# A change to a kernel

A Trainium2 kernel in raw Bass. Each change is traced through the code before it is run; then its result is given, and at the end why.

## The inputs

From the reference program:

~~~python
D_MODEL = 2048
BATCH = 1
SEQ = 256
DEPTH = 1
PLE_DIM = 256
MIX_WIDTH = D_MODEL
HG_KEY = 128
HG_VAL = 128
HG_WIDTH = MIX_WIDTH // 2
HG_HEADS = HG_WIDTH // HG_KEY
ATT_HEAD_DIM = 128
ATT_WIDTH = MIX_WIDTH - HG_WIDTH
ATT_HEADS = ATT_WIDTH // ATT_HEAD_DIM
DILATED_BRANCHES = ((128, 1), (512, 4), (2048, 16))
ATT_BLOCK = 128
CHUNK = 64
D_FF = 5632
CONV_WIDTH = 3
EPS = 1e-6
IN_SIZES = (HG_WIDTH, HG_WIDTH, HG_WIDTH, HG_WIDTH, ATT_WIDTH, ATT_WIDTH, ATT_WIDTH)
IN_COLS = sum(IN_SIZES)
MEM_LEN = 256
HEAD_DIM = 128
N_CONV_GROUPS = 4
CONV_W = N_CONV_GROUPS * HEAD_DIM
CONV_K = 31
N_FOX_HEADS = 8
FOX_W = N_FOX_HEADS * HEAD_DIM
N_MEM_HEADS = 4
MEM_W = N_MEM_HEADS * HEAD_DIM
MIX_W = CONV_W + FOX_W + MEM_W
Q_BLOCK = 128
FORGET_BIAS_INIT = 2.0
D_IN = 3 * CONV_W + 4 * FOX_W + N_FOX_HEADS + 2 * MEM_W
_drawn_inputs = setup_inputs
def setup_inputs(seed=0):
    out = dict(first_inputs(seed))
    for name, value in second_inputs(seed + 1).items():
        if name != "x":
            out[name + "_2"] = value
    return out
def setup_inputs(seed=0):
    import zlib
    import numpy as np
    out = dict(_drawn_inputs(seed))
    spreads = {}
    factors = {'conv_b': 3.489,
     'mem_2': 3.391,
     'norm_g_2': 4.972,
     'mem_norm_g_2': 8.0,
     'b_f_2': 64.0,
     'conv_b_2': 39.043,
     'conv_ln_g_2': 42.152,
     'conv_ln_b_2': 171.871,
     'w_mem_kv_2': 3.228}
    for name, (base, spread) in spreads.items():
        noise = np.random.default_rng([zlib.crc32(name.encode()), seed]).standard_normal(out[name].shape)
        drawn = base * np.exp(spread * noise) if base else spread * noise
        out[name] = __import__('jax').numpy.asarray(drawn.astype(out[name].dtype))
    for name, factor in factors.items():
        out[name] = (out[name] * factor).astype(out[name].dtype)
    return out
~~~

## The kernel

This version passes the check below. Parts that the changes do not touch are left out, as marked.

~~~python
from contextlib import ExitStack
import numpy as np
import concourse.bass as bass
from concourse import mybir
F32 = mybir.dt.float32
F32R = mybir.dt.float32r
BF16 = mybir.dt.bfloat16
U8 = mybir.dt.uint8
ALU = mybir.AluOpType
ACT = mybir.ActivationFunctionType
AX_X = mybir.AxisListType.X
P = 128
T = 256
D = 2048
KT = D // P
# ... lines 16 to 23 left out
NS = 4
# ... lines 25 to 35 left out
G_OUT, U_OUT = 60, 60
# ... lines 37 to 44 left out
G_MEM, U_MEM = 290, 232
G_CG, U_CG = 298, 240
G_PW = 302
G_OUT2, U_OUT2 = 303, 244
FOX_GROUP = 4
FOX_CELLS = FOX_GROUP * P
FOX_BLOCKS = 3
# ... lines 52 to 57 stand in the diff
    at = 0
    for name, n in (("lb", HEADS), ("hgrn_norm", HEADS), ("ln_mix_post", KT), ("ln_ffn_pre", KT),
                    ("conv", 4 * 2 * FT), ("ln_ffn_post", KT), ("norm_g_2", KT), ("mem_norm_g_2", KT),
                    ("taps", GROUPS * TAPS), ("conv_b_2", GROUPS), ("conv_ln_g", GROUPS), ("conv_ln_b", GROUPS),
                    ("final_g", KT)):
        V[name] = at
        at += n
# ... lines 65 to 79 left out
def build(nc, a, out):
    with ExitStack() as ctx:
        def sem(name):
            return ctx.enter_context(nc.semaphore(name))
# ... lines 84 to 113 left out
        cols = sb("cols", [P, 32])
        dummy = sb("dummy", [P, 8])
        x_col = dummy[:, 4:6]
# ... lines 117 to 119 left out
        mult = sb("mult", [P, 3 * P], BF16)
# ... lines 121 to 129 left out
        KB = 1024
# ... lines 131 to 134 left out
        xs_mix = big[:, 0:KT, :]
# ... lines 136 to 227 left out
        y_parts = (slice(0, 4), slice(4, 8), slice(8, 10), slice(10, 12), slice(12, 14), slice(14, 16))
        h4 = over("h4", a_at, 0, [P, TILES_OUT, T])
        token_sum = over("token_sum", a_at, 12 * KB, [P, TOKEN_CELLS])
        token_sq = over("token_sq", a_at, 14 * KB, [P, TOKEN_CELLS])
        o_out = over("o_out", a_at, 16 * KB, [P, 2, D])
        token_gain = over("token_gain", big_at, 80 * KB, [P, TOKEN_CELLS])
        token_rest = over("token_rest", big_at, 82 * KB, [P, TOKEN_CELLS])
        token_gained = over("token_gained", big_at, 84 * KB, [P, 2, TOKEN_CELLS])
        assert at[0] <= nc.sbuf_top, at[0] - nc.sbuf_top
        ps = ctx.enter_context(nc.psum_tensor("ps", [P, 2, 2 * T], F32))
        ps_lev = ctx.enter_context(nc.psum_tensor("ps_lev", [P, 2, 2, T], F32))
        ps_sc = ctx.enter_context(nc.psum_tensor("ps_sc", [P, 2 * T], F32))
        ps_t = ctx.enter_context(nc.psum_tensor("ps_t", [P, 2 * T], F32))
        bank_a = ctx.enter_context(nc.psum_tensor("bank_a", [P, 2 * T], F32))
        ps_a, ps_cross = bank_a[:, 0:T], bank_a[:, T:T + P]
        bank_b = ctx.enter_context(nc.psum_tensor("bank_b", [P, 2 * T], F32))
        ps_b = bank_b[:, 0:T]
# ... lines 245 to 253 stand in the diff
            if name not in S:
                S[name] = sem(name)
# ... lines 256 to 267 stand in the diff
            return s(kind), n
        steps = {name: (kind, n * count) for kind, count, names in (
            ("square_added", KT, ("mixed_acc", "y_acc", "h3_acc", "h4_acc")),
            ("gain_put", KT, ("mixed_gain", "y_gain", "h4_gain")),
            ("residual_made", QUARTERS, ("h1_made", "h2_made")),
            ("tile_high", KT, ("xs_mem_hi", "xs_u_hi")),
            ("quarter_squared", QUARTERS, ("x_squared", "h1_sq")),
        ) for n, name in enumerate(names)}
# ... lines 276 to 279 left out
        w_hi, w_lo, w_used = sem("w_hi"), sem("w_lo"), sem("w_used")
        part_made, small_ready, out_free = sem("part_made"), sem("small_ready"), sem("out_free")
# ... lines 282 to 285 left out
        def output_made(eng, g, o, last, before):
            eng.wait_ge(*((w_used, g + 1) if o == last else (part_made, before + o + 1)))
        block = ctx.enter_context(nc.Block())
        def x_part(c):
            return slice(KT + c * KT * T // QUARTERS if c else 0, KT + (c + 1) * KT * T // QUARTERS)
        def x_pair(n):
            return slice(KT + 2 * n * T if n else 0, KT + 2 * (n + 1) * T)
# ... lines 293 to 300 left out
        def split_of(k):
            return next(n for n, (k0, k1) in enumerate(SPLITS) if k0 <= k < k1)
        def landings(i, per, start, j):
            return i * (16 * per // NS) + 16 * ((start + j) // NS + 1)
        def by_tile(t, first, tile, m, inner=1):
            return bass.AP(t.tensor, t.offset + first, [t.ap[0], (tile, 2), (2 * m, P // (2 * m)), (inner, m)])
        def key_half(t, m):
            return by_tile(t, 0, P + m, m)
        def query_half(t, m, width=P):
# ... lines 310 to 315 stand in the diff
            return G_FOX + gr * FOX_GROUP * (1 + FOX_BLOCKS)
        def fox_block(i):
            return fox_values_block(i // FOX_GROUP) + FOX_GROUP + FOX_BLOCKS * (i % FOX_GROUP)
        def fox_output(i):
            return U_FOX + FOX_BLOCKS * i
        def column(name, i, n=1):
            return vec[:, bass.ds(V[name] + i, n)]
        @block.sync
        def _(sp):
            def load(g, source, slot):
                if not (isinstance(g, int) and g <= FIRST):
                    sp.wait_ge(w_used, g - (NS - 1))
                width = source.shape[-1]
                sp.dma_start(stage[:, slot, 0:width], source).then_inc(w_landed[slot], 16)
            def load_run(start, count, source):
                n = count // NS
                with sp.Fori(0, n) as i:
# ... lines 333 to 336 left out
            def constant(dst, name, done="consts_in"):
                full = tuple(slice(None) for _ in dst.shape)
                sp.dma_start(dst[full], a[name]).then_inc(s(done), 16)
            for n, (k0, k1) in enumerate(CHUNKS):
                sp.dma_start(three[:, k0:k1, :, :], a["w_three"][:, k0:k1, :, :]).then_inc(chunk_landed(n), 16)
            load(3, a["w_a"][3 - FIRST], 3)
            load(4, a["w_a"][4 - FIRST], 0)
            sp.dma_start(vec[:, :], a["vec"]).then_inc(s("consts_in"), 16)
# ... lines 345 to 351 left out
            load_run(2 * NS, G_OUT - 2 * NS, a["w_a"][2 * NS - FIRST:G_OUT - FIRST])
            load_run(G_OUT, NS, a["w_a"][G_OUT - FIRST:G_OUT + NS - FIRST])
            sp.wait_ge(s("mix_done"), HEADS)
            for c in range(2 * QUARTERS):
                load(G_OUT + NS + c, a["w_a"][G_OUT + NS + c - FIRST], (G_OUT + NS + c) % NS)
                if c >= QUARTERS:
                    part = x_part(c - QUARTERS)
                    sp.dma_start(x_in[:, part], a["xT"][:, part]).then_inc(s("later_in"), 16)
            load_run(G_OUT + 3 * NS, G_UP - G_OUT - 3 * NS, a["w_a"][G_OUT + 3 * NS - FIRST:G_UP - FIRST])
            load_run(G_UP, NS, a["w_a"][G_UP - FIRST:G_UP + NS - FIRST])
            sp.dma_start(mem_again[:, :, :], a["memT"]).then_inc(s("later_in"), 16)
            load_run(G_UP + NS, G_DOWN - G_UP - NS, a["w_a"][G_UP + NS - FIRST:G_DOWN - FIRST])
            load_run(G_DOWN, 4, a["w_down"][0:4])
            sp.wait_ge(w_used, G_DOWN)
            sp.dma_start(p_raw[:, :, :], a["pT"]).then_inc(s("side_in"), 16)
# ... lines 367 to 369 left out
            sp.wait_ge(w_hi, G_PG + 1)
            sp.dma_start(ahead[:, :], a["w_b"][G_AHEAD - G_PE]).then_inc(w_landed[G_AHEAD % NS], 16)
            load_run(G_AHEAD + 1, G_CONV + 3 - G_AHEAD, a["w_b"][G_AHEAD + 1 - G_PE:])
            sp.wait_ge(s("h3_ready"), KT)
            sp.dma_start(bias_fox, a["bias_fox"]).then_inc(s("fox_in"), 16)
            sp.dma_start(wfg[:, :, :], a["wfg"]).then_inc(s("fox_in"), 16)
            load_run(G_CONV + 4, G_FOX + 1 - G_CONV, a["w_b"][G_CONV + 4 - G_PE:])
            sp.wait_ge(*event("c_ready"))
            sp.dma_start(a["c_rows"], cc[:, :]).then_inc(s("fox_in"), 16)
            load(G_FOX + 5, a["w_b"][G_FOX + 5 - G_PE], (G_FOX + 5) % NS)
            sp.wait_ge(s("fox_in"), 3 * 16)
            sp.dma_start(c_wide[:, :, :], a["c_rows"].rearrange("(o h) t -> o h t", o=1).to_broadcast([P, HEADS, T])).then_inc(s("fox_in"), 16)
            load_run(G_FOX + 6, G_OUT2 + NS - G_FOX - 6, a["w_b"][G_FOX + 6 - G_PE:G_OUT2 + NS - G_PE])
            sp.dma_start(token_gain[:, :], a["g_tail"].to_broadcast([P, TOKEN_CELLS])).then_inc(s("side_in"), 16)
            load_run(G_OUT2 + NS, N_BLOCKS - G_OUT2 - NS, a["w_b"][G_OUT2 + NS - G_PE:])
            features = slice(0, TILES_OUT * P)
            sp.wait_ge(*event("out_0"))
# ... lines 387 to 400 stand in the diff
            chain = Chain(act, scalar_step)
            link = chain.link
            def ahead_hi():
                act.wait_ge(w_landed[G_AHEAD % NS], landings(0, NS, G_AHEAD, 0))
                act.wait_ge(w_used, G_AHEAD - NS + 1)
                act.activation(whi[:, G_AHEAD % NS, :], ahead[:, :], ACT.Copy).then_inc(w_hi, 1)
            def hi(start, i, per, j, cells=KT):
                slot = (start + j) % NS
                act.wait_ge(w_landed[slot], landings(i, per, start, j))
                act.activation(whi[:, slot, 0:cells * P], stage[:, slot, 0:cells * P], ACT.Copy).then_inc(w_hi, 1)
            def hi_in_halves(g):
                slot = g % NS
                act.wait_ge(w_landed[slot], landings(0, NS, g, 0))
                act.activation(whi[:, slot, 0:BW // 2], stage[:, slot, 0:BW // 2], ACT.Copy).then_inc(s("part_hi"), 1)
                act.activation(whi[:, slot, BW // 2:], stage[:, slot, BW // 2:], ACT.Copy).then_inc(w_hi, 1)
            def evac(u, b, ahead=0, bank=None, blocks=1):
                act.wait_ge(w_used, u + ahead + 1)
                act.wait_ge(out_free, u + 1)
                act.activation(small[:, b, :], (ps[:, b, :] if bank is None else bank)[:, T:2 * T], ACT.Copy).then_inc(small_ready, blocks)
            def inverse_root(t, waits, done, tables=True):
# ... lines 421 to 424 left out
                act.activation(t, t, ACT.Exp, scale=-0.5).then_inc(done, 1)
            def root_tables():
                act.preload_act_table_set("natural_log_exp_and_others")
            def norm(t, name, sums):
                act.wait_ge(*event(name + "_summed"))
                link(act.activation(t, sums, ACT.Ln, scale=1.0 / D, bias=eps[:, 0:1]))
                act.activation(t, t, ACT.Exp, scale=-0.5).then_inc(event(name + "_norm")[0], 1)
            def split_hi(dst, src, done, scale=1.0):
                act.activation(dst, src, ACT.Copy, scale=scale).then_inc(step(done, 0)[0] if done in steps else s(done), 1)
# ... lines 434 to 436 left out
            act.wait_ge(out_free, FIRST)
            act.activation(dummy[:, 1:2], dummy[:, 0:1], ACT.Copy).then_inc(small_ready, FIRST)
# ... lines 439 to 442 left out
            def x_tile_hi(c):
                await_x(act, c)
                act.activation(act_a[:, c, 0:T], h[:, c, :], ACT.Copy, scale=x_gain[:, c:c + 1]).then_inc(s("xs_x_hi"), 1)
            act.wait_ge(s("xg"), WHOLE)
            act.activation(act_a[:, quarter(0), 0:T], xg[:, :, :], ACT.Copy).then_inc(s("xs_x_hi"), 1)
            squared(0)
            for k0, k1 in SPLITS:
# ... lines 450 to 453 left out
                act.activation(three_hi[:, k0:k1, :, :], three[:, k0:k1, :, :], ACT.Copy).then_inc(s("part_hi"), 1)
# ... lines 455 to 457 left out
            act.activation(whi[:, 3, BW // 2:], stage[:, 3, BW // 2:], ACT.Copy).then_inc(s("part_hi"), 1)
            act.activation(whi[:, 3, 0:BW // 2], stage[:, 3, 0:BW // 2], ACT.Copy).then_inc(w_hi, FIRST + 1)
# ... lines 460 to 466 left out
            def attention_turned(n):
                wait(act, "p_turned", n + 1)
                act.activation(pT[:, :], ps_t[:, 0:3 * P], ACT.Copy).then_inc(s("pT_ready"), 1)
            def attention_out(n):
                wait(act, "att_out", n + 1)
                for half, order in ((slice(0, P), slice(0, P)), (slice(P, T), slice(T - 1, P - 1, -1))):
                    act.activation(xs_mix[:, bass.ds(HEADS + n, 1), half], ps_b[:, order].unsqueeze(1), ACT.Copy).then_inc(s("att_hi"), 1)
            def recurrence_out(n):
                wait(act, "o_done", 2 * n + 2)
                act.activation(xs_mix[:, bass.ds(n, 1), 0:T], osb[:, :].unsqueeze(1), ACT.Copy).then_inc(s("o_hi"), 1)
            def tanh(e, x, lin, done, i, scale=1.0):
                wait(act, lin, i + 1)
                act.activation(e[:, :], x[:, :], ACT.Tanh, scale=scale).then_inc(s(done), 1)
            def turned(dst, ready):
                act.wait_ge(s(ready), 1)
                act.activation(dst, ps_t[:, 0:T].rearrange("p (a b) -> p a b", a=2), ACT.Copy).then_inc(s("values_kept"), 1)
            def values_kept(i, u):
                act.wait_ge(w_used, u + 5 + 1)
                wait(act, "hg_out", i)
                wait(act, "att_out", i)
                for t in range(2):
                    act.activation(values[:, t, :, :], ps_t[:, t * T:(t + 1) * T].rearrange("p (a b) -> p a b", a=2), ACT.Copy,
                                   scale=x_col[:, t:t + 1]).then_inc(s("values_kept"), 1)
            def attention_exp(i):
                wait(act, "att_max", i + 1)
                act.activation(sm[:, 0:P], sm[:, 0:P], ACT.Exp, bias=cols[:, 2:3]).then_inc(s("att_exp"), 1)
                act.activation(sm[:, P:3 * P], sm[:, P:3 * P], ACT.Exp, bias=cols[:, 3:4]).then_inc(s("att_exp"), 1)
            def cross(i):
                wait(act, "lev_ready", i * 5 + 5)
                act.activation(sT[:, P:2 * P], ps_cross, ACT.Copy).then_inc(s("cross_ready"), 1)
# ... lines 497 to 500 left out
            def first_head():
# ... lines 502 to 512 left out
                act.activation(x_col[:, :], ps_t[:, T:2 * T:P], ACT.Copy).then_inc(event("x_col")[0], 1)
# ... lines 514 to 518 left out
            def second_head():
# ... lines 520 to 525 left out
                act.activation(ones_r[:, :], ones[:, :], ACT.Copy).then_inc(event("ones_rounded")[0], 1)
# ... lines 527 to 542 left out
                act.wait_ge(*event("x_col"))
# ... lines 544 to 718 left out
            def split_h3(k):
                act.wait_ge(s("h3_ready"), k + 1)
                act.activation(act_a[:, bass.ds(k, 1), 0:T], h[:, bass.ds(k, 1), :], ACT.Copy,
                               scale=column("norm_g_2", k)).then_inc(s("xs_n_hi"), 1)
            def gate_blocks(i, first=False):
                for j in range(4):
# ... lines 725 to 732 left out
                    act.wait_ge(out_free, U_PG + k + 3)
# ... lines 734 to 741 left out
            for n in range(GROUPS):
# ... lines 743 to 750 left out
                if n == GROUPS - 1:
                    root_tables()
                    act.wait_ge(*event("z_abs"))
                    act.activation(z1[:, :], z1[:, :], ACT.Exp, scale=-1.0).then_inc(event("z_exp")[0], 1)
                    act.wait_ge(*event("z_exp"))
                    act.activation(z1[:, :], z1[:, :], ACT.Ln, bias=1.0).then_inc(event("z_ln")[0], 1)
                act.wait_ge(s("cv_lin"), n + 1)
                act.activation(ce[:, :], cx[:, 1, :], ACT.Tanh, scale=0.5).then_inc(s("cv_sig"), 1)
                if n == 0:
                    hi(G_CONV, 0, 0, 4)
            def fox_turned(n):
                wait(act, "fp_turned", n + 1)
                act.activation(fpT[:, 0:3 * P], ps_t[:, 0:3 * P], ACT.Copy).then_inc(s("fpT_ready"), 1)
            def fox_out(n):
                wait(act, "fo_done", n + 1)
                act.activation(xs_y[:, bass.ds(GROUPS + n, 1), 0:T], fo[:, :].unsqueeze(1), ACT.Copy).then_inc(s("fo_hi"), 1)
# ... lines 767 to 773 left out
            def tap_products(i, j):
# ... lines 775 to 777 left out
                for k in range(GROUPS):
                    act.activation(made[:, k:k + 1, :], upad[:, k:k + 1, bass.ds(4 * i + j, T)], ACT.Copy,
                                   scale=tap_column(4 * i + j, k)).then_inc(s("product_made"), 1)
# ... lines 781 to 794 left out
            def fox_values_kept(gr):
                act.wait_ge(w_used, fox_values_block(gr) + FOX_GROUP)
                wait(act, "fo_ready", gr * FOX_GROUP)
                act.wait_ge(*event("rcol_ready"))
                for t in range(2):
                    act.activation(fvfour[:, t, :], wide_banks[t], ACT.Copy, scale=cols[:, 28 + t:29 + t]).then_inc(s("fvtok_ready"), 1)
            def fox_head(i, before=None):
# ... lines 802 to 817 left out
                act.activation(fge[:, :], fgx[:, :], ACT.Tanh, scale=0.5).then_inc(s("fg_tanh"), 1)
                wait(act, "fox_max", i + 1)
                act.activation(fs[:, 0:P], fs[:, 0:P], ACT.Exp, bias=cols[:, 10:11], accum_out=cols[:, 12:13]).then_inc(s("fox_exp"), 1)
                act.activation(fs[:, P:3 * P], fs[:, P:3 * P], ACT.Exp, bias=cols[:, 11:12], accum_out=cols[:, 13:14]).then_inc(s("fox_exp"), 1)
# ... lines 822 to 826 left out
            def memory_turned(n):
                act.wait_ge(s("mp_turned"), n + 1)
                act.activation(fpT[:, :], ps_t[:, :], ACT.Copy).then_inc(s("mpT_ready"), 1)
            def memory_out(n):
                act.wait_ge(s("mo_done"), n + 1)
                act.activation(xs_y[:, GROUPS + HEADS + n, 0:T], fo[:, :], ACT.Copy).then_inc(s("mo_hi"), 1)
            for n in range(MEM_HEADS):
# ... lines 834 to 843 left out
                for t in range(2):
                    act.activation(fs[:, t * T:t * T + T], ps_sc[:, t * T:t * T + T], ACT.Exp, bias=cols[:, 20 + t:21 + t],
                                   accum_out=cols[:, 22 + t:23 + t]).then_inc(s("mem_exp"), 1)
                act.wait_ge(s("mg_lin"), n + 1)
                act.activation(fge[:, :], fgx[:, :], ACT.Tanh, scale=0.5).then_inc(s("mg_tanh"), 1)
                act.wait_ge(s("mv_turned"), n + 1)
                act.activation(fvtok[:, :, :], ps_b.rearrange("p (a b) -> p a b", a=2), ACT.Copy).then_inc(s("mvtok_ready"), 1)
            act.wait_ge(s("cl_ready"), GROUPS)
            act.activation(usq[:, :, :], uc[:, :, :], ACT.Tanh, scale=0.5).then_inc(event("cl_sig")[0], 1)
            for k in range(GROUPS):
# ... lines 854 to 857 left out
                if k == 0:
                    act.wait_ge(*event("cs_ready"))
                    act.activation(xs_cv[:, :, 0:T], uc[:, :, :], ACT.Copy).then_inc(s("xs_cv_hi"), 1)
# ... lines 861 to 863 left out
                act.activation(usq[:, k, :], sg_c[:, k, :], ACT.Tanh, scale=0.5).then_inc(s("cg_sig"), 1)
# ... lines 865 to 874 left out
            act.wait_ge(*event("rest_turned"))
            act.activation(token_rest[:, :], bank_b[:, :], ACT.Copy).then_inc(event("rest_kept")[0], 1)
            def token_root_made(half, src):
                one = slice(half, half + 1)
                squares = act.activation(token_sq[:, :], src, ACT.Square, accum_out=cols[:, 2 + half:3 + half])
                if half:
                    squares.then_inc(event("squared_1")[0], 1)
                    act.wait_ge(*event("squared_1"))
                else:
                    link(squares)
                act.wait_ge(*event("base_ready"))
# ... lines 886 to 901 stand in the diff
            link = chain.link
            def lo(start, i, per, j, cells=KT):
                dve.wait_ge(w_hi, i * per + (start + j + 1))
                slot = (start + j) % NS
                part = slice(0, cells * P)
                dve.tensor_tensor(wlo[:, slot, part], stage[:, slot, part], whi[:, slot, part].bitcast(F32),
                                  ALU.subtract).then_inc(w_lo, 1)
            def ahead_lo():
                dve.wait_ge(w_hi, G_AHEAD + 1)
                dve.tensor_tensor(wlo[:, G_AHEAD % NS, :], ahead[:, :], whi[:, G_AHEAD % NS, :].bitcast(F32),
                                  ALU.subtract).then_inc(w_lo, 1)
            def lo_in_halves(g, parts_before):
# ... lines 914 to 917 left out
                dve.tensor_tensor(wlo[:, slot, BW // 2:], stage[:, slot, BW // 2:], whi[:, slot, BW // 2:].bitcast(F32),
                                  ALU.subtract).then_inc(w_lo, 1)
            def add(u, b, dst=None, bank=None, blocks=1):
                dve.wait_ge(small_ready, u + 1)
                dve.tensor_tensor(tmp[:, b, :] if dst is None else dst, (ps[:, b, :] if bank is None else bank)[:, 0:T], small[:, b, :],
                                  ALU.add).then_inc(out_free, blocks)
            def scaled(u, b, dst, done, by=None, factor=None):
                dve.wait_ge(out_free, u + 3)
# ... lines 926 to 931 left out
            def queries_scaled(u, b):
                dve.wait_ge(out_free, u + 3)
# ... lines 934 to 939 left out
            dve.memset(dummy[:, :], 0.0).then_inc(out_free, FIRST)
            dve.memset(warm[:, :], 0.0).then_inc(out_free, 2)
# ... lines 942 to 975 left out
            dve.tensor_tensor(wlo[:, 3, 0:BW // 2], stage[:, 3, 0:BW // 2], whi[:, 3, 0:BW // 2].bitcast(F32),
                              ALU.subtract).then_inc(w_lo, FIRST + 1)
# ... lines 978 to 986 left out
            middle, half, ex = cols[:, 16:24], cols[:, 24:32], cols[:, 8:16]
# ... lines 988 to 1009 left out
            def attention_split(n):
                wait(dve, "att_hi", 2 * n + 2)
                for half, order, low in ((slice(0, P), slice(0, P), slice(T, T + P)),
                                         (slice(P, T), slice(T - 1, P - 1, -1), slice(T + P, 2 * T))):
                    dve.tensor_tensor(xs_mix[:, bass.ds(HEADS + n, 1), low], ps_b[:, order].unsqueeze(1),
                                      xs_mix[:, bass.ds(HEADS + n, 1), half].bitcast(F32), ALU.subtract).then_inc(s("att_split"), 1)
# ... lines 1016 to 1020 left out
            def recurrence_split(n):
                wait(dve, "o_hi", n + 1)
                dve.tensor_tensor(xs_mix[:, bass.ds(n, 1), T:2 * T], osb[:, :].unsqueeze(1),
                                  xs_mix[:, bass.ds(n, 1), 0:T].bitcast(F32), ALU.subtract).then_inc(s("mix_done"), 1)
# ... lines 1025 to 1050 left out
            def attention_max(i):
# ... lines 1052 to 1056 left out
                dve.tensor_scalar(cols[:, 2:4], cols[:, 0:2], -1.0, None, ALU.mult).then_inc(s("att_max"), 1)
            def attention_weights(i):
# ... lines 1059 to 1063 left out
                dve.tensor_scalar(sm[:, 0:P], sm[:, 0:P], cols[:, 6:7], None, ALU.mult).then_inc(s("p_ready"), 1)
                dve.tensor_scalar(sm[:, P:3 * P], sm[:, P:3 * P], cols[:, 7:8], None, ALU.mult).then_inc(s("p_ready"), 1)
# ... lines 1066 to 1397 left out
            def forget_gate():
                dve.wait_ge(*event("z_ln"))
# ... lines 1400 to 1409 left out
            def fox_values(gr, before=None):
                for j in range(FOX_GROUP):
                    lo(fox_values_block(gr) + j + 3, 0, 0, 0)
                    if gr == 0 and j == 0:
                        dve.wait_ge(*event("rstd_turned"))
                        dve.tensor_copy(cols[:, 28:30], bank_b[:, 0:T:P]).then_inc(event("rcol_ready")[0], 1)
# ... lines 1416 to 1419 left out
            def fox_head(i, before=None):
# ... lines 1421 to 1439 left out
                dve.tensor_scalar(cols[:, 10:12], cols[:, 8:10], -1.0, None, ALU.mult).then_inc(s("fox_max"), 1)
# ... lines 1441 to 1443 left out
                dve.tensor_scalar(fs[:, 0:P], fs[:, 0:P], cols[:, 14:15], None, ALU.mult).then_inc(s("fp_ready"), 1)
                dve.tensor_scalar(fs[:, P:3 * P], fs[:, P:3 * P], cols[:, 15:16], None, ALU.mult).then_inc(s("fp_ready"), 1)
# ... lines 1446 to 1464 left out
            for n in range(MEM_HEADS):
                u = U_MEM + 2 * n
                if n == 3:
                    dve.wait_ge(*event("usq_summed"))
# ... lines 1469 to 1476 left out
                dve.tensor_scalar(cols[:, 20:22], cols[:, 18:20], -1.0, None, ALU.mult).then_inc(s("mem_max"), 1)
# ... lines 1478 to 1482 left out
                for t in range(2):
                    dve.tensor_scalar(fs[:, t * T:t * T + T], fs[:, t * T:t * T + T], cols[:, 24 + t:25 + t], None,
# ... lines 1485 to 1496 left out
            dve.wait_ge(*event("cl_sig"))
# ... lines 1498 to 1524 left out
            def out2(i, j, ahead):
# ... lines 1526 to 1529 left out
                dve.wait_ge(out_free, u + 3)
                k = 4 * i + j
                dve.tensor_tensor(h4[:, bass.ds(k, 1), :], tmp[:, j % 2:j % 2 + 1, :], h[:, bass.ds(k, 1), :],
# ... lines 1533 to 1537 left out
            dve.wait_ge(*event("rest_turned"))
            dve.tensor_scalar(cols[:, 0:2], ps_a[:, 0:2], 1.0 / D, EPS, ALU.mult, ALU.add).then_inc(event("base_ready")[0], 1)
            def first_tokens_scaled():
                dve.wait_ge(*event("spread_0"))
                n = TILES_OUT // OUT_PARTS
                by = ps_sc[:, 0:P].unsqueeze(1).to_broadcast([P, n, P])
                for c in range(OUT_PARTS):
                    made = o_out[:, 0, tail_part(c)].rearrange("p (k t) -> p k t", t=P)
# ... lines 1546 to 1554 stand in the diff
            dve.tensor_tensor(token_sum[:, :], wide_banks[0], token_rest[:, :], ALU.add).then_inc(event("token_summed")[0], 1)
            dve.wait_ge(*event("token_summed"))
            dve.tensor_tensor(token_gained[:, 0, :], token_sum[:, :], token_gain[:, :], ALU.mult).then_inc(event("gained_0")[0], 1)
            dve.wait_ge(*step("h4_gain", TILES_OUT))
            first_tokens_scaled()
            dve.wait_ge(*event("squared_1"))
            dve.tensor_tensor(token_gained[:, 1, :], wide_banks[1], token_gain[:, :], ALU.mult).then_inc(event("gained_1")[0], 1)
            last_tokens_scaled()
        @block.gpsimd
        def _(pool):
# ... lines 1565 to 1606 left out
            squares_and_gain(KT, lambda i: mixed[:, bass.ds(i, 1), :], sq1[:, :].unsqueeze(1),
                             lambda i: pool.wait_ge(out_free, U_OUT + i + 3), "mixed", "ln_mix_post")
            pool.wait_ge(*event("h1_norm"))
            def token_norm(i, first=False):
                for q in range(4):
                    n = 4 * i + q
                    pool.wait_ge(out_free, U_UP + n + 3)
# ... lines 1614 to 1636 left out
            squares_and_gain(KT - 1, lambda i: y[:, bass.ds(i, 1), :], sq2[:, :].unsqueeze(1),
                             lambda i: pool.wait_ge(out_free, U_DOWN + i + 3), "y", "ln_ffn_post")
# ... lines 1639 to 1644 left out
            def add_tap(i, j):
                made = (sg_c, usq)[j % 2]
                for half in range(2):
                    pair = slice(2 * half, 2 * half + 2)
                    pool.wait_ge(s("product_made"), i * 16 + 4 * j + 2 * half + 2)
                    if not (isinstance(i, int) and j == 1):
                        pool.wait_ge(s("product_added"), i * 8 + 2 * (j - 1) + half - 1)
# ... lines 1652 to 1673 left out
            squares_and_gain(TILES_OUT, lambda i: h4[:, bass.ds(i, 1), :], sq4[:, 0:1, :],
                             lambda i: pool.wait_ge(s("h4_ready"), i + 1), "h4", "final_g")
        @block.tensor
        def _(pe):
# ... lines 1678 to 1682 left out
            def cells(slot, bank, xs, order, opens=True, closes=True, ready=None):
                for n, c in enumerate(order):
                    if ready is not None:
                        ready(c)
                    ins = product(slot, c, xs[:, c, :], bank, opens and n == 0, closes and n == len(order) - 1)
                return ins
            def await_block(start, i, per, j, u):
                pe.wait_ge(w_lo, i * per + (start + j + 1))
                pe.wait_ge(out_free, u + 1)
            def whole(start, i, per, j, u, bank, xs, order=tuple(range(KT)), ready=None):
                await_block(start, i, per, j, u)
                cells((start + j) % NS, bank, xs, order, ready=ready).then_inc(w_used, 1)
# ... lines 1695 to 1699 left out
            def turn(dst, src, done, inc=1):
                ins = pe.transpose(dst, src, ident[:, :])
                if inc:
                    ins.then_inc(s(done), 1)
# ... lines 1704 to 1771 left out
            def token_values(start, i, n):
# ... lines 1773 to 1775 left out
                pe.wait_ge(w_lo, i * 8 + (start + 4 + n + 1))
                for c in range(KT // 2):
                    k, cell = n * KT // 2 + c, slice(c * T, (c + 1) * T)
                    for t in range(2):
                        half = ps_t[:, t * T:(t + 1) * T]
# ... lines 1781 to 1784 left out
                ins.then_inc(w_used, 1)
# ... lines 1786 to 1799 left out
            def attention_value_turned():
                pe.wait_ge(s("av_ready"), 1)
                pe.wait_ge(s("values_kept"), 1)
                pe.wait_ge(*event("x_col"))
# ... lines 1804 to 1810 left out
            def last_block(start, i, u, b):
# ... lines 1812 to 1814 left out
                cells((start + 6) % NS, b, act_a, range(7 * KT // 8, KT), opens=False).then_inc(w_used, 1)
            def first_head():
                u = U_MIX
                pe.wait_ge(out_free, FIRST + 2)
# ... lines 1819 to 1821 left out
                for k in range(KT):
# ... lines 1823 to 1835 left out
                    if k in freed:
                        ins.then_inc(w_used, 1)
# ... lines 1838 to 1843 left out
                cells(3, 1, act_a, (*range(WHOLE + 2, KT // 2), *range(WHOLE)), opens=False).then_inc(w_used, 1)
# ... lines 1845 to 1851 left out
            def second_head():
# ... lines 1853 to 1858 left out
                cells((start + 1) % NS, 0, act_a, range(KT // 4, KT), opens=False).then_inc(w_used, 1)
                attention_out(0)
                await_block(start, 1, 8, 2, u + 2)
                cells((start + 2) % NS, 1, act_a, range(6), closes=False)
                levels(0, range(4, LEVELS + 1))
                cells((start + 2) % NS, 1, act_a, range(6, KT), opens=False).then_inc(w_used, 1)
                await_block(start, 1, 8, 3, u + 3)
                cells((start + 3) % NS, 0, act_a, range(5), closes=False)
                recurrence_weighted(0)
                cells((start + 3) % NS, 0, act_a, range(5, KT), opens=False).then_inc(w_used, 1)
                token_values(start, 1, 0)
                pe.wait_ge(*event("ones_rounded"))
# ... lines 1871 to 1874 left out
                whole(start, 1, 8, 6, u + 6, 1, act_a)
                levels(1, range(4, LEVELS + 1))
            def mixers_head(i, before, memory=True, behind=0):
                start, u = G_MIX - 2 - behind, U_MIX + i * 8 - 2 - behind
                whole(start, i, 8, 0, u, behind, act_a)
                recurrence_weighted(before)
                attention_turned(before)
                whole(start, i, 8, 1, u + 1, 1 - behind, act_a)
                whole(start, i, 8, 2, u + 2, behind, act_a)
                whole(start, i, 8, 3, u + 3, 1 - behind, act_a)
# ... lines 1885 to 1890 left out
                if memory:
                    whole(start, i, 8, 6, u + 6, behind, act_a)
# ... lines 1893 to 1895 left out
                if memory:
                    pe.wait_ge(s("xs_mem"), KT)
                    whole(start, i, 8, 7, u + 7, 1 - behind, xs_mem)
# ... lines 1899 to 1904 left out
            late = (HEADS - 1, 2 * HEADS - 1)
            known = [c for c in range(KT) if c not in (*late, HEADS - 2)] + [HEADS - 2]
            first, half = 5, 11
            pe.wait_ge(s("mix_done"), HEADS - 2)
            pe.wait_ge(s("att_split"), 2 * HEADS - 2)
            await_block(G_OUT, 0, 0, 0, U_OUT)
            cells(G_OUT % NS, 0, xs_mix, known[:4], closes=False)
            recurrence_weighted(HEADS - 1)
            cells(G_OUT % NS, 0, xs_mix, known[4:], opens=False, closes=False,
                  ready=lambda c: c == HEADS - 2 and pe.wait_ge(s("mix_done"), HEADS - 1))
            await_block(G_OUT, 0, 0, 1, U_OUT + 1)
            cells((G_OUT + 1) % NS, 1, xs_mix, known[:first], closes=False)
            recurrence_summed(HEADS - 1)
            attention_turned(HEADS - 1)
            cells((G_OUT + 1) % NS, 1, xs_mix, known[first:half], opens=False, closes=False)
            attention_out(HEADS - 1)
            cells((G_OUT + 1) % NS, 1, xs_mix, known[half:], opens=False, closes=False)
            pe.wait_ge(w_lo, G_OUT + 3)
# ... lines 1923 to 1932 stand in the diff
            await_block(G_FILL, 0, 0, 0, U_FILL)
            cells(G_FILL % NS, 0, xs_mem, range(KT // 2), closes=False)
            column_sums(ps_a, [acc[:, :]], lambda n: step("mixed_acc", KT), "mixed_summed")
            cells(G_FILL % NS, 0, xs_mem, range(KT // 2, KT), opens=False).then_inc(w_used, 1)
            for j in range(1, 4):
                whole(G_FILL, 0, 0, j, U_FILL + j, j % 2, xs_mem)
            for part in (slice(0, KT // 2), quarter(2), quarter(3)):
                for j, bank in enumerate(wide_banks):
                    if part.start == 0:
                        pe.wait_ge(w_lo, G_UP + j + 1)
                    ins = cells((G_UP + j) % NS, bank, act_a, range(KT)[part], opens=part.start == 0, closes=part.stop == KT,
                                ready=None if j else lambda c: pe.wait_ge(s("xs_u"), c + 1))
                    if part.stop == KT:
                        ins.then_inc(w_used, 1)
            pe.wait_ge(w_lo, G_UP + 3)
            pe.wait_ge(out_free, U_UP + 1)
            cells((G_UP + 2) % NS, 0, act_a, range(KT)).then_inc(w_used, 1)
            pe.wait_ge(w_lo, G_UP + 4)
            pe.wait_ge(out_free, U_UP + 2)
            cells((G_UP + 3) % NS, 1, act_a, range(KT // 4), closes=False)
            column_sums(ps_b, [acc[:, :]], lambda n: event("h1_halved"), "h1_summed")
            cells((G_UP + 3) % NS, 1, act_a, range(KT // 4, KT), opens=False).then_inc(w_used, 1)
            with pe.Fori(0, FT // 2 - 1) as i:
                for j in range(4):
                    whole(G_UP + 4, i, 4, j, U_UP + 4 + 4 * i + j, j % 2, act_a)
            column_sums(ps_sc[:, 0:T], [acc[:, :]], lambda n: event("mem_sum"), "mem_summed")
            with pe.Fori(0, KT // 2) as i:
                for j in range(8):
                    part, bank = j % 4, j // 4
                    pe.wait_ge(w_lo, G_DOWN + 8 * i + j + 1)
                    if part == 0:
                        pe.wait_ge(out_free, U_DOWN + 2 * i + bank + 1)
# ... lines 1965 to 1969 left out
                    ins.then_inc(w_used, 1)
# ... lines 1971 to 1973 left out
            def parts(g, outs, last, per, xs, pairs_from=None):
                pe.wait_ge(w_lo, g + 1)
                for o in outs:
                    if pairs_from is None:
                        place = whole_outputs[o]
                    else:
# ... lines 1980 to 1982 left out
                        if pair >= len(pair_banks) - 2:
                            pe.wait_ge(out_free, U_PG + 2)
                        place = pair_place(pairs_from + o)
                    for c in range(per):
                        cell = slice((o * per + c) * P, (o * per + c + 1) * P)
# ... lines 1988 to 1991 left out
                    ins.then_inc(w_used if o == last else part_made, 1)
# ... lines 1993 to 1997 left out
            for part in (slice(0, KT // 2), *y_parts[2:]):
                opens = part.start == 0
                for j in range(3):
                    if opens:
                        pe.wait_ge(s("pe_kept"), (2, 3, 4)[j])
                        pe.wait_ge(w_lo, G_PG + j + 1)
# ... lines 2004 to 2007 left out
                    if part.stop == KT:
                        ins.then_inc(w_used, 1)
            pe.wait_ge(w_lo, G_PG + 4)
            pe.wait_ge(out_free, U_PG + 3)
            cells((G_PG + 3) % NS, gate_banks[3], xs_h, range(KT)).then_inc(w_used, 1)
# ... lines 2013 to 2015 left out
            late = KT - 2
# ... lines 2017 to 2020 left out
            for j in range(2):
                cells((G_CONV + j) % NS, j, act_a, range(late, KT), opens=False,
                      ready=None if j else lambda c: pe.wait_ge(s("xs_n"), c + 1)).then_inc(w_used, 1)
            column_sums(ps_b, [acc[:, :]], lambda n: step("h3_acc", KT), "h3_summed")
            for j in range(2, 2 * GROUPS):
# ... lines 2026 to 2032 left out
                if j == 2 * GROUPS - 2:
                    pe.wait_ge(*event("fl_added"))
                    pe.matmul(ps_t[0:HEADS, 0:T], row_parts[:, :], fs[:, 0:T], start=True, stop=True).then_inc(event("fl_ready")[0], 1)
# ... lines 2036 to 2043 left out
            def fox_values(gr, before=None):
                for j in range(FOX_GROUP):
                    g = fox_values_block(gr) + j
                    pe.wait_ge(w_lo, g + 1)
# ... lines 2048 to 2055 left out
                    ins.then_inc(w_used, 1)
# ... lines 2057 to 2094 left out
            for n in range(MEM_HEADS):
# ... lines 2096 to 2100 left out
                else:
                    await_block(G_MEM, 0, 0, 1, u + 1)
                    cells((G_MEM + 1) % NS, 1, act_a, range(KT // 2), closes=False)
                    fox_turned(HEADS - 1)
                    cells((G_MEM + 1) % NS, 1, act_a, range(KT // 2, KT), opens=False).then_inc(w_used, 1)
# ... lines 2106 to 2110 left out
                turn(ps_b[:, 0:P], mkv[:, MEM_HEADS + n, 0:P], None, 0)
                turn(ps_b[:, P:T], mkv[:, MEM_HEADS + n, P:T], "mv_turned")
                if n == 0:
                    column_sums(ps_lev[:, 0, 0, :], [sg_c[:, 2, :]], lambda n: event("uc_sum"), "uc_summed")
                if n == 2:
                    column_sums(ps_lev[:, 1, 0, :], [usq[:, 0, :]], lambda n: event("usq_sum"), "usq_summed")
            for k in range(GROUPS):
                whole(G_CG, 0, 0, k, U_CG + k, k % 2, act_a)
# ... lines 2119 to 2127 left out
            with pe.Fori(0, 3) as i:
                for j in range(4):
                    whole(G_OUT2, i, 4, j, U_OUT2 + 4 * i + j, j % 2, xs_y, order,
                          ready=None if j else lambda c: c == 0 and pe.wait_ge(s("xs_yc"), GROUPS))
            def tokens(j, half, last=False, part=range(KT // 4)):
                slot = (G_OUT2 + TILES_OUT + j) % NS
                pe.wait_ge(w_lo, G_OUT2 + TILES_OUT + j + 1)
                for c in part:
                    k = j * (KT // 4) + c
                    cell = slice(c * TOKEN_CELLS, (c + 1) * TOKEN_CELLS)
                    x_hi, x_lo = xs_y[:, k, half * P:(half + 1) * P], xs_y[:, k, T + half * P:T + (half + 1) * P]
                    pe.matmul(wide_banks[half], x_hi, whi[:, slot, cell], start=k == 0, stop=False)
                    pe.matmul(wide_banks[half], x_hi, wlo[:, slot, cell], start=False, stop=False)
                    ins = pe.matmul(wide_banks[half], x_lo, whi[:, slot, cell], start=False, stop=k == KT - 1)
                if last:
                    ins.then_inc(event(f"tokens_{half}")[0], 1)
            def root_spread():
                pe.wait_ge(*event("root_0"))
                pe.matmul(ps_sc[:, 0:P], cols[:, 6:7].to_broadcast([P, P]), ident[:, :], start=True, stop=True).then_inc(event("spread_0")[0], 1)
# ... lines 2147 to 2149 left out
            pe.wait_ge(*step("h4_acc", TILES_OUT))
            for half in range(2):
                pe.matmul(ps_a[:, half:half + 1], acc[:, half * P:(half + 1) * P], ones[:, 0:1], start=True, stop=True)
            for n in range(KT - TILES_OUT):
                pe.matmul(wide_banks[1][:, n * P:(n + 1) * P], h[:, TILES_OUT + n, P:T], ident[:, :], start=False, stop=False)
            for n in range(KT - TILES_OUT - 1):
                turn(bank_b[:, n * P:(n + 1) * P], h[:, TILES_OUT + n, 0:P], None, 0)
            turn(bank_b[:, 3 * P:], h[:, KT - 1, 0:P], "summed")
            tokens(2, 0)
            tokens(3, 0, last=True)
            tokens(1, 1)
            tokens(2, 1, part=range(2))
            root_spread()
            tokens(2, 1, part=range(2, 4))
# ... lines 2164 to 2173 stand in the diff
    f32, b16 = np.float32, mybir.dt.np(BF16)
    get = {n: np.asarray(x) for n, x in inputs.items()}
    def features(x):
        return np.ascontiguousarray(x.T.reshape(-1, P, x.shape[0]).transpose(1, 0, 2))
    def vector(x):
        return x.reshape(-1, P).T
    def blocks(w):
# ... lines 2181 to 2207 left out
    last = get["w_out_2"][0][:, TILES_OUT * P:].reshape(4, KT // 4, P, TOKEN_CELLS).transpose(0, 2, 1, 3).reshape(4, P, BW)
    w_b = np.concatenate([w_pe, blocks(get["w_pg"][0]), conv, fox, mem, blocks(cv_g), pw, blocks(get["w_out_2"][0][:, :TILES_OUT * P]), last])
# ... lines 2210 to 2254 left out
~~~

## The check

Each version is built for the chip and then run in the instruction-level simulator with its race detector on. The run must end, and the outputs must be finite and agree with the reference within bounds. A version can fail by a data race, a semaphore race, a deadlock, NaN or inf, wrong values, a read of memory that it has not written, or a refusal by the build. The simulator fills memory that was never written with NaN and refuses most reads of bytes that still belong to an earlier tile.

## Change 1, to the kernel above

~~~diff
--- before.py
+++ after.py
@@ -52,6 +52,7 @@
 TILES_OUT = KT - 4
 TOKEN_CELLS = (KT - TILES_OUT) * P
 OUT_PARTS = 3
+TAIL = (2, 0, 1, 3)
 N_BLOCKS = 319
 V = {}
 def _vector_columns():
@@ -245,9 +246,9 @@
         wide_banks = [ps_lev[:, b, :, :].rearrange("p a b -> p (a b)") for b in range(2)]
         first_outputs = [ps_lev[:, 0, 0, :], ps_lev[:, 1, 0, :], ps_b]
         gate_banks = [wide_banks[1], ps_sc[:, :], ps_t[:, :], wide_banks[1]]
-        out_banks = [ps[:, 0, :], ps[:, 1, :], wide_banks[0], ps[:, 1, :]]
+        out_banks = [ps[:, 0, :], ps[:, 1, :], *wide_banks]
         whole_outputs = [ps_lev[:, 0, 0, :], ps_lev[:, 1, 0, :], ps_sc[:, 0:T], ps_t[:, 0:T]]
-        tail_banks = [ps[:, 0, :], ps[:, 1, :], ps_t[:, :]]
+        tail_banks = [ps[:, 0, :], ps[:, 1, :], ps_t[:, :], bank_b[:, :]]
         pair_banks = [*wide_banks, ps_sc[:, :], ps_t[:, :], bank_b[:, :], ps[:, 0, :], ps[:, 1, :]]
         S = {}
         def s(name):
@@ -256,12 +257,12 @@
             return S[name]
         once = {name: (kind, n + 1) for kind, names in (
             ("summed", ("x_summed", "x_turned", "mixed_summed", "h1_summed", "mem_summed", "y_summed", "h3_summed", "fl_parts", "fl_ready", "rstd_turned", "uc_summed",
-                        "usq_summed", "rest_turned", "tokens_0", "spread_0", "tokens_1", "part_turned_2", "part_turned_0", "part_turned_1")),
+                        "usq_summed", "rest_turned", "tokens_0", "spread_0", "tokens_1", "groups_turned", "last_group_turned")),
             ("mean_square", ("uc_ms",)),
             ("normed", ("x_norm", "mixed_norm", "h1_norm", "mem_norm", "y_norm", "h3_norm", "uc_norm")),
             ("squares_added", ("mem_sum", "uc_sum", "usq_sum")),
             ("vector_made", ("x_halved", "h1_halved", "wfg_ready", "fl_added", "z_abs", "c_ready", "rcol_ready", "usq_ready", "cs_ready", "base_ready", "token_summed", "gained_0", "gained_1")),
-            ("scalar_made", ("x_col", "ones_rounded", "z_exp", "z_ln", "cl_sig", "rest_kept", "root_0", "out_0", "squared_1", "root_1", "part_out_2", "out_1")),
+            ("scalar_made", ("x_col", "ones_rounded", "z_exp", "z_ln", "cl_sig", "rest_kept", "root_0", "out_0", "squared_1", "root_1", "half_out_0", "half_out_1", "half_out_2", "half_out_3")),
         ) for n, name in enumerate(names)}
         def event(name):
             kind, n = once[name]
@@ -310,6 +311,10 @@
             return by_tile(t, m, width - m, m)
         def tail_part(c):
             return slice(c * TILES_OUT * P // OUT_PARTS, (c + 1) * TILES_OUT * P // OUT_PARTS)
+        def tail_half(c, m):
+            return slice((2 * c + m) * T, (2 * c + m + 1) * T)
+        def tail_turned(n, m):
+            return tail_banks[2 * (n // 2) + m][:, n % 2 * T:(n % 2 + 1) * T]
         def quarter(c):
             return slice(c * KT // QUARTERS, (c + 1) * KT // QUARTERS)
         def fox_values_block(gr):
@@ -387,14 +392,10 @@
             sp.dma_start(out[0][:, TILES_OUT * P:], o_out[:, 0, TILES_OUT * P:]).then_inc(s("out_done"), 16)
             sp.wait_ge(s("o_ready"), OUT_PARTS)
             sp.dma_start(out[0][:, features], o_out[:, 0, features]).then_inc(s("out_done"), 16)
-            sp.wait_ge(*event("part_out_2"))
-            sp.dma_start(out[1][:, tail_part(2)], o_out[:, 1, tail_part(2)]).then_inc(s("out_done"), 16)
-            sp.wait_ge(s("o_ready"), OUT_PARTS + 1)
-            sp.dma_start(out[1][:, tail_part(0)], o_out[:, 1, tail_part(0)]).then_inc(s("out_done"), 16)
-            sp.wait_ge(*event("out_1"))
-            sp.dma_start(out[1][:, TILES_OUT * P:], o_out[:, 1, TILES_OUT * P:]).then_inc(s("out_done"), 16)
-            sp.wait_ge(s("o_ready"), OUT_PARTS + 2)
-            sp.dma_start(out[1][:, tail_part(1)], o_out[:, 1, tail_part(1)]).then_inc(s("out_done"), 16)
+            for n, c in enumerate(TAIL):
+                sp.wait_ge(s("o_ready"), OUT_PARTS + n + 1)
+                sp.wait_ge(*event(f"half_out_{n}"))
+                sp.dma_start(out[1][:, tail_part(c)], o_out[:, 1, tail_part(c)]).then_inc(s("out_done"), 16)
             sp.wait_ge(s("out_done"), (3 + OUT_PARTS) * 16)
         @block.scalar
         def _(act):
@@ -886,16 +887,20 @@
                 link(act.activation(cols[:, 4 + half:5 + half], cols[:, 2 + half:3 + half], ACT.Ln, scale=1.0 / D, bias=cols[:, one]))
                 act.activation(cols[:, 6 + half:7 + half], cols[:, 4 + half:5 + half], ACT.Exp, scale=-0.5).then_inc(event(f"root_{half}")[0], 1)
                 act.wait_ge(*event(f"root_{half}"))
-                if half:
-                    act.wait_ge(*event("part_turned_2"))
-                    act.activation(o_out[:, 1, tail_part(2)], tail_banks[2], ACT.Copy, scale=cols[:, 7:8]).then_inc(event("part_out_2")[0], 1)
-                act.wait_ge(*event(f"gained_{half}"))
-                act.activation(o_out[:, half, TILES_OUT * P:], token_gained[:, half, :], ACT.Copy,
-                               scale=cols[:, 6 + half:7 + half]).then_inc(event(f"out_{half}")[0], 1)
             act.wait_ge(*event("token_summed"))
             token_root_made(0, token_sum[:, :])
+            act.wait_ge(*event("gained_0"))
+            act.activation(o_out[:, 0, TILES_OUT * P:], token_gained[:, 0, :], ACT.Copy, scale=cols[:, 6:7]).then_inc(event("out_0")[0], 1)
             act.wait_ge(*event("tokens_1"))
             token_root_made(1, wide_banks[1])
+            for n, c in enumerate(TAIL):
+                if n < OUT_PARTS:
+                    act.wait_ge(*event("last_group_turned" if n == 2 else "groups_turned"))
+                    half = tail_turned(n, 1)
+                else:
+                    act.wait_ge(*event("gained_1"))
+                    half = token_gained[:, 1, T:2 * T]
+                act.activation(o_out[:, 1, tail_half(c, 1)], half, ACT.Copy, scale=cols[:, 7:8]).then_inc(event(f"half_out_{n}")[0], 1)
         @block.vector
         def _(dve):
             chain = Chain(dve, vector_step)
@@ -1546,9 +1551,13 @@
                     dve.tensor_tensor(made, h4[:, c * n:(c + 1) * n, 0:P], by, ALU.mult).then_inc(s("o_ready"), 1)
             def last_tokens_scaled():
                 dve.wait_ge(*event("root_1"))
-                for c in range(OUT_PARTS - 1):
-                    dve.wait_ge(*event(f"part_turned_{c}"))
-                    dve.tensor_scalar(o_out[:, 1, tail_part(c)], tail_banks[c], cols[:, 7:8], None, ALU.mult).then_inc(s("o_ready"), 1)
+                for n, c in enumerate(TAIL):
+                    if n < OUT_PARTS:
+                        dve.wait_ge(*event("last_group_turned" if n == 2 else "groups_turned"))
+                    else:
+                        dve.wait_ge(*event("gained_1"))
+                    half = tail_turned(n, 0) if n < OUT_PARTS else token_gained[:, 1, 0:T]
+                    dve.tensor_scalar(o_out[:, 1, tail_half(c, 0)], half, cols[:, 7:8], None, ALU.mult).then_inc(s("o_ready"), 1)
             dve.wait_ge(s("side_in"), 2 * 16)
             dve.wait_ge(*event("rest_kept"))
             dve.wait_ge(*event("tokens_0"))
@@ -1923,10 +1932,13 @@
             cells((G_OUT + 2) % NS, out_banks[2], xs_mix, known[:4], closes=False)
             pe.wait_ge(s("att_split"), 2 * HEADS)
             pe.wait_ge(s("mix_done"), HEADS)
-            for j in range(2):
+            cells(G_OUT % NS, out_banks[0], xs_mix, late, opens=False).then_inc(w_used, 1)
+            cells((G_OUT + 2) % NS, out_banks[2], xs_mix, known[4:], opens=False, closes=False)
+            for j in range(1, 3):
                 cells((G_OUT + j) % NS, out_banks[j], xs_mix, late, opens=False).then_inc(w_used, 1)
-            cells((G_OUT + 2) % NS, out_banks[2], xs_mix, (*known[4:], *late), opens=False).then_inc(w_used, 1)
-            whole(G_OUT, 0, 0, 3, U_OUT + 3, out_banks[3], xs_mix)
+            pe.wait_ge(w_lo, G_OUT + 4)
+            pe.wait_ge(out_free, U_OUT + 3)
+            cells((G_OUT + 3) % NS, out_banks[3], xs_mix, range(KT)).then_inc(w_used, 1)
             with pe.Fori(0, 3) as i:
                 for j in range(4):
                     whole(G_OUT + 4, i, 4, j, U_OUT + 4 + 4 * i + j, j % 2, xs_mix)
@@ -2164,10 +2176,10 @@
             tokens(3, 1, last=True)
             pe.wait_ge(*step("h4_gain", TILES_OUT))
             n = TILES_OUT // OUT_PARTS
-            for c in (2, 0, 1):
-                for k in range(n - 1):
-                    turn(tail_banks[c][:, k * P:(k + 1) * P], h4[:, c * n + k, P:T], None, 0)
-                turn(tail_banks[c][:, (n - 1) * P:], h4[:, c * n + n - 1, P:T], "summed")
+            pe.wait_ge(*event("rest_kept"))
+            for m, c in enumerate(TAIL[:OUT_PARTS]):
+                for k in range(n):
+                    turn(tail_turned(m, k // 2)[:, k % 2 * P:(k % 2 + 1) * P], h4[:, c * n + k, P:T], "summed", m and k == n - 1)
 def kernel(**inputs):
     import concourse.bacc as bacc
     from concourse.bass_utils import run_bass_kernel_spmd
~~~

### Trace

1. Hunks in order.
- `TAIL = (2, 0, 1, 3)` is new.
- `out_banks[3]` moves from `ps[:, 1, :]` to `wide_banks[1]`. `tail_banks` gains `bank_b[:, :]`.
- Event lists: `part_turned_*` become `groups_turned` and `last_group_turned`. `part_out_2` and `out_1` become `half_out_0` to `half_out_3`.
- New helpers: `tail_half` and `tail_turned`.
- SP: four output DMAs in a loop, each with two waits.
- ACT: the first-half output leaves `token_root_made`, and four half-part copies are added.
- DVE: four half-part scalings replace two whole-part ones.
- PE, first output blocks: late cells reordered, and block 3 opened by explicit waits.
- PE, tail: transposes into four banks after `rest_kept`.

2. Event numbers. Counting the "summed" list gives rest_turned 13, tokens_0 14, spread_0 15, tokens_1 16, groups_turned 17 and last_group_turned 18. In the tail, the increment argument is `m and k == n - 1`, with `n = 12 // 3 = 4`. For m=0 it is 0 on every k, so nothing is posted. For m=1 only k=3 posts (17), and for m=2 only k=3 posts (18). `tokens(3, 1, last=True)` posts 16 earlier on the same engine. The values match the posts one for one. The scalar list gives rest_kept 6, root_0 7, out_0 8, squared_1 9, root_1 10 and half_out 11 to 14. ACT issues them in exactly that sequence: rest_kept, `token_root_made(0)`, out_0, `token_root_made(1)` with squared_1 and root_1, then the loop.

3. Where do transposes land, and do readers look there? `tail_turned(n, m)` is `tail_banks[2 * (n // 2) + m]`, columns `n % 2 * T`.
- m=0, c=2: h4 tiles 8, 9 go to ps bank 0 columns 0:256. Tiles 10, 11 go to ps bank 1 columns 0:256.
- m=1, c=0: tiles 0, 1 go to ps bank 0 columns 256:512. Tiles 2, 3 go to ps bank 1 columns 256:512.
- m=2, c=1: tiles 4, 5 go to ps_t 0:256, and tiles 6, 7 to bank_b 0:256.
DVE writes the m=0 half to `tail_half(c, 0)`. For c=2 that is 1024:1280, features of tiles 8, 9. ACT writes 1280:1536, tiles 10, 11. For c=3 the halves are 1536:1792 and 1792:2048, fed from `token_gained[:, 1, 0:T]` and `T:2T`. Coverage is complete and the values belong to their columns.

4. Can two engines meet in one bank? PSUM conflicts go by bank and quadrant, reads against reads included, as the Trainium skill's PSUM page states. DVE reads ps bank 0 twice, then ps_t; ACT reads ps bank 1 twice, then bank_b. They never share. Both wait for groups_turned even at n=0, so PE has left ps banks 0 and 1. PE is then in ps_t and bank_b, which are read only after 18. This is why m=0 needs no event. PE's matmuls complete in program order (the Trainium skill's TensorE page), so one increment on the last transpose covers those before it.

5. Reuse of bank_b. Its previous content is the rest turn, read by `act.activation(token_rest[:, :], bank_b[:, :], ...)` posting rest_kept. PE now has `pe.wait_ge(*event("rest_kept"))` ahead of the transposes. ACT reaches it after rest_turned, which PE posts earlier, so the wait forms no cycle. For ps banks 0 and 1, PE waits `h4_gain` at TILES_OUT. Those values derive from h4, whose adds consumed the last `ps` blocks. The ps_t tail already had this guard. Each transpose may clear bits over the bank, but no accumulation is open there and data stays.

6. ACT operands. `scale=cols[:, 7:8]` is written by the Exp posting root_1, and ACT waits on root_1 inside `token_root_made`. out_0 uses `cols[:, 6:7]` after the root_0 wait and `gained_0`. Output is SBUF fp32, input PSUM or SBUF, widths 256 to 256: legal. The local `half` in the loop is separate from the function parameter. The `gained_1` wait stands before the token_gained read. DVE waits on its own gained_1 too, which closes its read after write.

7. Cycle check for the end: DVE waits gained_0, h4_gain, spread_0, squared_1. The last comes from ACT after tokens_1, posted by PE after `root_spread`. PE there waits root_0, which ACT posts before out_0. ACT's out_0 waits gained_0, which DVE posts before first_tokens_scaled. No loop.

8. SP: `o_ready` starts with 3 posts from the first tokens. The loop waits 4, 5, 6, 7 and DVE posts four more, each DMA also waiting on half_out_n. Part c is 512c to 512c+512, both halves written. Row 0 tail, row 0 features and four parts give 6 DMAs, 96, equal to `(3 + OUT_PARTS) * 16`.

9. The output blocks. PE finishes block 0's late cells (w_used +1), then puts known[4:] of block 2 in wide_banks[0] with no close. Then j=1 and j=2 late cells each post w_used, with the close on the last. Posts keep order 0, 1, 2. Each cell of block 2 occurs once: known[:4], known[4:], late. `w_lo >= G_OUT + 3` was already awaited.

10. Block 3 waited `out_free >= U_OUT + 4`, meaning add of block 1 done, since add u brings the count to u+3 (`dve.wait_ge(out_free, u + 3)` after add). It now waits U_OUT+3, add of block 0 only. Is block 1 overwritten? Only if block 3 stayed in ps bank 1; it now writes wide_banks[1]. Its former content is the last head's levels, and PE has passed `mix_done` HEADS, which depends on them. `w_lo >= G_OUT + 4` equals the old weight wait. Next, block 4 writes ps bank 0 after out_free U_OUT+5 (add 2), and block 5 writes ps bank 1 after add 3, both later than blocks 0 and 1 were read. So the weaker wait is sufficient.

11. Who evacuates block 3, and from where? The ACT and DVE calls for these blocks are in left-out lines. `evac` and `add` take `bank=`, and PE used `out_banks[3]` by name, so a table lookup on both readers is plausible, but the printed lines do not show it. The next writer of wide_banks[1] is the G_UP loop, gated by `xs_u`, which follows h1 and so all mixer outputs. During block 3 DVE may read wide_banks[0] for block 2 while PE or ACT uses wide_banks[1]: separate banks.

12. Weighing: no printed fault is met. The riskiest new access is the transpose into bank_b over the rest sums, closed by `pe.wait_ge(*event("rest_kept"))`. The relaxed wait for block 3 is second, closed by its own bank. Remaining doubt sits in the unseen readers of `out_banks[3]`. The forecast is a pass.

Verdict before the run: it passes the check (chance of passing: 87 in 100).

### Result

The version passed the check. It also gave the right result on a Trainium2 chip.

## Why change 1 passed

A near version failed with a data race:

~~~text
RaceCondition: Single-core race (core 0)
READ(token_gained_153) without proper synchronization with prior op WRITE(token_gained_153) which is DVE instruction #1537, but this READ is only synchronized with DVE instructions through #1533.
Prior Instruction I-4892 : DVE TensorTensor wait:S[scalar_made]>=9 out=[dt.float32@token_gained_153_set+512:[[1024, 128], [1, 512]]] in=[dt.float32@ps_lev_set+512:[[1024, 128], [1, 512]], dt.float32@token_gain_151_set:[[512, 128], [1, 512]]] op=AluOpType.mult  update:S[vector_made]++1
[cut]
~~~

From that version to this one:

~~~diff
--- before.py
+++ after.py
@@ -1555,4 +1555,6 @@
                     if n < OUT_PARTS:
                         dve.wait_ge(*event("last_group_turned" if n == 2 else "groups_turned"))
+                    else:
+                        dve.wait_ge(*event("gained_1"))
                     half = tail_turned(n, 0) if n < OUT_PARTS else token_gained[:, 1, 0:T]
                     dve.tensor_scalar(o_out[:, 1, tail_half(c, 0)], half, cols[:, 7:8], None, ALU.mult).then_inc(s("o_ready"), 1)
~~~

The change moves half of the last token tail from ACT to DVE. At `n = 3`, DVE reads `token_gained[:, 1, 0:T]`, which DVE itself wrote in the `gained_1` multiply. The old code had only ACT read it, behind `act.wait_ge(*event(f"gained_{half}"))`. The new DVE read is kept right by `dve.wait_ge(*event("gained_1"))` in the `else` branch, and ACT's half has its own `act.wait_ge(*event("gained_1"))`.

The near version lacks only the DVE wait. Its message names the write as DVE #1537, a TensorTensor into `token_gained_153` that waits `scalar_made>=9`. That is `squared_1`, number 9 in the list, so this is the `gained_1` multiply. The reader is cut from the message. The one line pair that differs is the DVE wait before the `tensor_scalar` at `n = 3`, the only DVE read of `token_gained`, so that is the reader, synchronized only through #1533.

The deciding rule is that program order on DVE does not cover a read after a write. The message applies it, and the Trainium skill's VectorE page says the same. That page also measured one intervening DVE op removing the stale read, and three scalings stand between here, so whether the near version would give wrong values on a chip is not shown.

The bank moves hold on the printed lines: DVE drains ps bank 0 and `ps_t`, ACT drains ps bank 1 and `bank_b`, and `rest_kept` guards `bank_b`.

The trace in hindsight. The forecast was right. Step 6 decided it: "DVE waits on its own gained_1 too" is exactly the line that the near version lacks. Step 12 instead ranked the `bank_b` transposes as the riskiest access.

Step 7 is false in "DVE waits gained_0". DVE posts `gained_0` and goes straight to the `h4_gain` wait; only ACT waits on it. The absence of a cycle still holds.

Steps 10 and 11 rested on left-out lines: the last head's levels in `wide_banks[1]`, and the ACT and DVE calls that evacuate block 3. The pass settles for this check that block 3 is read from the right bank and that the weaker `out_free` wait suffices.

To carry over. When work on a buffer is moved to the engine that wrote it, check that a wait or an explicit drain puts the reader after the write even on the same DVE queue, above all on the one loop trip that takes a different source.
